# A change to a kernel

A Trainium2 kernel in Tile. Each change is traced through the code before it is run; then its result is given, and at the end why.

## The inputs

From the reference program:

~~~python
D_MODEL = 1024
BATCH = 1
SEQ = 1024
DEPTH = 2
N_MIXERS = 2
CONV_EXPAND = 2
CONV_WIDTH = D_MODEL * CONV_EXPAND
CONV_K = 3
HEAD_DIM = 64
HEADS_PER_GROUP = D_MODEL // HEAD_DIM
DILATED_GROUPS = ((128, 1), (512, 4), (2048, 16))
N_GROUPS = len(DILATED_GROUPS)
ATTN_WIDTH = HEADS_PER_GROUP * HEAD_DIM
QKV_COLS = N_GROUPS * 3 * ATTN_WIDTH
BLOCK = 128
N_BUCKETS = 32
MAX_DISTANCE = 2048
EPS = 1e-6
N_CONV_LAYERS = (DEPTH + 1) // 2
N_ATTN_LAYERS = DEPTH // 2
kernel_name = "hybrid_shortconv_dilated_attn_trunk"
_drawn_inputs = setup_inputs
def setup_inputs(seed: int = 0) -> dict:
    key = jax.random.key(seed)
    ks = jax.random.split(key, 12)
    f32 = jnp.float32
    nc, na = N_CONV_LAYERS, N_ATTN_LAYERS
    x = jax.random.normal(ks[0], (BATCH, SEQ, D_MODEL), f32)
    conv_norm = 1.0 + 0.1 * jax.random.normal(ks[1], (nc, D_MODEL), f32)
    conv_w_in = jax.random.normal(ks[2], (nc, D_MODEL, 4 * CONV_WIDTH), f32) * D_MODEL ** -0.5
    conv_w = jax.random.normal(ks[3], (nc, CONV_K, CONV_WIDTH), f32) * CONV_K ** -0.5
    conv_w_out = jax.random.normal(ks[4], (nc, CONV_WIDTH, D_MODEL), f32) * CONV_WIDTH ** -0.5
    attn_norm = 1.0 + 0.1 * jax.random.normal(ks[5], (na, D_MODEL), f32)
    attn_w_in = jax.random.normal(ks[6], (na, D_MODEL, QKV_COLS + ATTN_WIDTH), f32) * D_MODEL ** -0.5
    attn_q_gain = 1.0 + 0.1 * jax.random.normal(ks[7], (na, N_GROUPS, HEAD_DIM), f32)
    attn_k_gain = 1.0 + 0.1 * jax.random.normal(ks[8], (na, N_GROUPS, HEAD_DIM), f32)
    attn_w_out = jax.random.normal(ks[9], (na, ATTN_WIDTH, D_MODEL), f32) * ATTN_WIDTH ** -0.5
    rel_bias = 0.5 * jax.random.normal(ks[10], (N_BUCKETS, N_GROUPS * HEADS_PER_GROUP), f32)
    return {"x": x, "conv_norm": conv_norm, "conv_w_in": conv_w_in, "conv_w": conv_w,
            "conv_w_out": conv_w_out, "attn_norm": attn_norm, "attn_w_in": attn_w_in,
            "attn_q_gain": attn_q_gain, "attn_k_gain": attn_k_gain, "attn_w_out": attn_w_out,
            "rel_bias": rel_bias}
def setup_inputs(seed=0):
    import zlib
    import numpy as np
    out = dict(_drawn_inputs(seed))
    spreads = {}
    factors = {'attn_norm': 4.017, 'attn_q_gain': 8.0, 'attn_k_gain': 8.0}
    for name, (base, spread) in spreads.items():
        noise = np.random.default_rng([zlib.crc32(name.encode()), seed]).standard_normal(out[name].shape)
        drawn = base * np.exp(spread * noise) if base else spread * noise
        out[name] = __import__('jax').numpy.asarray(drawn.astype(out[name].dtype))
    for name, factor in factors.items():
        out[name] = (out[name] * factor).astype(out[name].dtype)
    return out
~~~

## The kernel

This version passes the check below. Parts that the changes do not touch are left out, as marked.

~~~python
import math
from contextlib import ExitStack
import numpy as np
import concourse.bass as bass
import concourse.tile as tile
from concourse import mybir
from concourse._compat import with_exitstack
F32 = mybir.dt.float32
F32R = mybir.dt.float32r
I32 = mybir.dt.int32
AF = mybir.ActivationFunctionType
OP = mybir.AluOpType
AX = mybir.AxisListType
PSUM = bass.MemoryType.PSUM
DRAM = bass.MemoryType.DRAM
P = 128
D = 1024
S = 1024
KT = D // P
HALF = 512
PAD = 64
E = 2048
NE = E // P
H = 16
HP = H // 2
G = 3
EPS = 1e-6
NEG = -1.0e30
@with_exitstack
def trunk(ctx: ExitStack, tc: tile.TileContext, a, out):
    nc = tc.nc
    consts = ctx.enter_context(tc.tile_pool(name="consts", bufs=1))
    dram = ctx.enter_context(tc.tile_pool(name="dram", bufs=1, space=DRAM))
    even = ctx.enter_context(tc.tile_pool(name="even", bufs=1, side="right"))
    nc.gpsimd.memset(even.tile([P, 8], F32, name="even"), 0.0)
    later = []
    def const(name, shape):
        t = consts.tile(shape, F32, name=name)
        later.append((t, name))
        return t
    def load_consts():
        for t, name in later:
            nc.sync.dma_start(t, a[name])
    def raw_row(src):
        raw = wp.tile([P, 1024], F32, name="wraw", tag="wraw", bufs=2)
        nc.sync.dma_start(raw, src)
        return raw
    def rsqrt(pool, src, n, name, y=None):
        if y is None:
            y = pool.tile([P, n], F32, name=name, tag=name)
        t = pool.tile([P, n], F32, name=name + "t", tag=name + "t")
        nc.vector.tensor_scalar(y.bitcast(I32), src.bitcast(I32), -0.5, 1597463007.0, op0=OP.mult, op1=OP.add)
        for _ in range(3):
            nc.vector.tensor_tensor(t, y, y, op=OP.mult)
            nc.vector.scalar_tensor_tensor(t, t, -0.5, src, op0=OP.mult, op1=OP.mult)
            nc.vector.scalar_tensor_tensor(y, t, 1.5, y, op0=OP.add, op1=OP.mult)
        return y
    g1 = consts.tile([P, KT], F32, name="conv_norm")
    nc.sync.dma_start(g1, a["conv_norm"])
    ident = const("ident", [P, P])
# ... lines 61 to 64 left out
    ng1 = consts.tile([P, KT], F32, name="ng1")
    ng2 = consts.tile([P, KT], F32, name="ng2")
    nc.vector.tensor_scalar(ng1, g1, -1.0, None, op0=OP.mult)
    ones = consts.tile([P, 1], F32, name="ones")
    nc.gpsimd.memset(ones, 1.0)
    ms2 = consts.tile([P, 8], F32, name="ms2")
    rtok = consts.tile([P, 8], F32, name="rtok")
    er2 = consts.tile([P, 32], F32, name="er2")
    sqacc = consts.tile([P, S], F32, name="sqacc")
    def mean_square(pool, acc, ps, n, view):
        for j in range(n):
            nc.tensor.matmul(ps[:, j:j + 1], view(acc, j), ones, start=True, stop=True)
    def stats(hf, pool, tmp):
        h4 = slice(4 * hf, 4 * hf + 4)
        ps = pool.tile([P, HALF], F32, name="st", tag="st")
        mean_square(tmp, sqacc, ps, 4, lambda t, j: t[:, hf * HALF + j * P:hf * HALF + (j + 1) * P])
        nc.vector.tensor_scalar(ms2[:, h4], ps[:, :4], 1.0 / D, EPS, op0=OP.mult, op1=OP.add)
        rsqrt(tmp, ms2[:, h4], 4, "rt", rtok[:, h4])
    def spread(hf, src, pool):
        cs = slice(hf * HALF, hf * HALF + HALF)
        pb = pool.tile([P, HALF], F32, name="st", tag="st")
        for j in range(4):
            b = hf * 4 + j
            nc.tensor.transpose(pb[:, j * P:(j + 1) * P], src[:, b:b + 1].to_broadcast([P, P]), ident)
        if src is rtok:
            nc.scalar.activation(R1[:, cs], pb, AF.Copy)
        else:
            mt = ftile()
            mc = mt.rearrange("p (c q) -> p c q", q=32)
            nc.vector.transpose(mc, pb.rearrange("p (c q) -> p c q", q=32))
            nc.vector.tensor_scalar(er2[:, hf * 16:(hf + 1) * 16], mc[:, :, 0], 8.0 * EPS, None, op0=OP.mult)
    R1 = sqacc
    x1d = dram.tile([KT, P, S], F32, name="x1d")
    vecd = dram.tile([G, H, 512], F32, name="vecd")
    sk0 = dram.tile([H, P * 385], F32, name="sk0")
    sk1 = dram.tile([H, P * 385], F32, name="sk1")
    sk2 = dram.tile([H, P * 257], F32, name="sk2")
    qkd = dram.tile([HP, G, 2, P, S], F32, name="qkd")
    vd = dram.tile([HP, G, 2, P, HALF], F32, name="vd")
    zd = dram.tile([HP, P, S], F32, name="zd")
    nld = dram.tile([HP, S, 2, 4], F32, name="nld")
    fd = dram.tile([HP, G, 2, S], F32, name="fd")
    ydc = dram.tile([2, NE, P, HALF], F32, name="ydc")
    def half(hf):
        return slice(hf * HALF, hf * HALF + HALF)
    def blk(t, g, b):
        if g == 0:
            return t[:, b * P:(b + 1) * P]
        if g == 1:
            return t.rearrange("p (n s c) -> p c n s", n=2, c=4)[:, b // 2, b % 2]
        return t[:, b * P:(b + 1) * P]
    with tc.tile_pool(name="wq", bufs=1) as wq, tc.tile_pool(name="sle", bufs=1) as sle, \
            tc.tile_pool(name="sl", bufs=1) as sl, \
            tc.tile_pool(name="fp", bufs=1, side="right") as fp, \
            tc.tile_pool(name="pp", bufs=3, space=PSUM) as pp, tc.tile_pool(name="cps", bufs=4, space=PSUM) as cps, tc.tile_pool(name="cst", bufs=1, space=PSUM) as cst:
        R2 = sqacc
        B, X = {}, {}
        def block(slot):
            pool = sle if slot in "ef" else sl
            return pool.tile([P, 4, 2, HALF], F32R, name="blk" + slot, tag="blk" + slot)
        def ftile():
            t = fp.tile([P, HALF], F32, name="f", tag="f", bufs=12)
            return t
        def gtile():
            t = cp.tile([P, HALF], F32, name="g", tag="g", bufs=3)
            return t
        def raw_w(src, parts=1):
            t = wq.tile([P, 1024], F32, name="wr", tag="wr", bufs=2)
            for c in range(parts):
                cs = slice(c * 1024 // parts, (c + 1) * 1024 // parts)
                nc.sync.dma_start(t[:, cs], src[:, cs])
            return t
        def split_w(src):
            t = wq.tile([P, 2, HALF], F32R, name="ws", tag="ws", bufs=8)
            nc.scalar.activation(t[:, 0], src, AF.Copy)
            nc.vector.tensor_tensor(t[:, 1], src, t[:, 0].bitcast(F32), op=OP.subtract)
            return t
# ... lines 142 to 159 left out
        def square(hf, kt):
            cs = slice(hf * HALF, hf * HALF + HALF)
            xt = X[hf, kt]
            if kt == 0:
                nc.scalar.activation(sqacc[:, cs], xt, AF.Square)
            else:
                nc.scalar.activation(xt, xt, AF.Square)
                nc.vector.tensor_tensor(sqacc[:, cs], sqacc[:, cs], xt, op=OP.add)
        def mixed(T):
            def x_tile(hf, kt):
                t = ftile()
                nc.sync.dma_start(t, a["x"][hf, kt])
                return t
            def put(n, i, t):
                if i == 0:
                    T[n] = block(" dcef"[n])
                nc.scalar.activation(T[n][:, i, 0], t, AF.Copy)
                nc.vector.tensor_tensor(T[n][:, i, 1], t, T[n][:, i, 0].bitcast(F32), op=OP.subtract)
# ... lines 178 to 194 left out
        def row_stats(hf):
            cs = slice(hf * HALF, hf * HALF + HALF)
            ps = cst.tile([P, HALF], F32, name="st", tag="st")
            mean_square(cp, sqacc, ps, 4, lambda t, j: t[:, hf * HALF + j * P:hf * HALF + (j + 1) * P])
            ms = cp.tile([P, 4], F32, name="ms", tag="ms")
            nc.vector.tensor_scalar(ms, ps[:, :4], 1.0 / D, EPS, op0=OP.mult, op1=OP.add)
            rts[hf] = rsqrt(cp, ms, 4, "rt")
        def row_spread(hf):
            cs = slice(hf * HALF, hf * HALF + HALF)
            rt = rts[hf]
            pb = cst.tile([P, HALF], F32, name="st", tag="st")
            for j in range(4):
                nc.tensor.transpose(pb[:, j * P:(j + 1) * P], rt[:, j:j + 1].to_broadcast([P, P]), ident)
            nc.scalar.activation(R[:, cs], pb, AF.Copy)
            nc.scalar.activation(R2[:, cs], R[:, cs], AF.Square)
        def tables(v):
# ... lines 211 to 215 left out
            def use():
                pv = cst.tile([P, HALF], F32, name="st", tag="st")
                nc.tensor.matmul(pv[:H], rel[:, v * H:(v + 1) * H], oh, start=True, stop=True)
                vs = ftile()[:H]
                nc.scalar.activation(vs, pv[:H], AF.Copy)
                nc.gpsimd.dma_start(vecd[v], vs)
            return use
        def skew(v, h0):
            sk, w = ((sk0, 384), (sk1, 384), (sk2, 256))[v]
            tc.keep_in_program_order(
                nc.gpsimd.dma_start(sk[h0:h0 + 4].rearrange("h (i m) -> i h m", m=w + 1)[:, :, :w],
                                    vecd[v, h0:h0 + 4][None, :, :w].to_broadcast([P, 4, w])))
        def prepare(s1_, s2_):
# ... lines 229 to 231 left out
            def mix(x, y, op):
                t = wq.tile([P, HALF], F32, name="sr", tag="sr", bufs=3)
                nc.gpsimd.tensor_tensor(t, x, y, op=op)
                return t
# ... lines 236 to 252 left out
            yield w
        def product(ps, w, b, new, end):
            for k in range(4):
                ws = slice(k * P, k * P + P)
                nc.tensor.matmul(ps, w[:, 0, ws], b[:, k, 0], start=new and k == 0, stop=False,
                                 skip_group_check=not new)
                nc.tensor.matmul(ps, w[:, 0, ws], b[:, k, 1], start=False, stop=False, skip_group_check=not new)
                nc.tensor.matmul(ps, w[:, 1, ws], b[:, k, 0], start=False, stop=end and k == 3,
                                 skip_group_check=not new)
        def copied(ps):
            t = ftile()
            nc.scalar.activation(t, ps, AF.Copy)
            return t
        def added(ps, m):
            nc.vector.tensor_tensor(m, ps, m, op=OP.add)
            return m
# ... lines 269 to 285 left out
        with tc.tile_pool(name="rp", bufs=1, side="right") as rp, tc.tile_pool(name="cp", bufs=2, side="right") as cp, \
                tc.manual_schedule(engines={mybir.EngineType.PE}):
            R = rp.tile([P, S], F32, name="R")
            rel = cp.tile([33, G * H], F32, name="rel", tag="rel", bufs=1)
            VB, US, TS, SZ = {}, {}, {}, {}
            def vb_of(e):
                if e not in VB:
                    VB[e] = cp.tile([P, 2 + S], F32, name="vb", tag="vb")
                    nc.gpsimd.memset(VB[e][:, 0:2], 0.0)
                return VB[e]
            def gate_z(e, hf, z):
                nc.scalar.activation(z, z, AF.Silu)
                nc.gpsimd.tensor_tensor(z, z, R[:, half(hf)], op=OP.mult)
                SZ[e, hf] = z
            def taps(e, hf):
                t = gtile()
                o, vb = hf * HALF, VB[e]
                nc.scalar.activation(t, vb[:, o:o + HALF], AF.Copy, scale=cw[:, e, 0:1])
                nc.vector.scalar_tensor_tensor(t, vb[:, o + 1:o + 1 + HALF], cw[:, e, 1:2], t, op0=OP.mult, op1=OP.add)
                nc.vector.scalar_tensor_tensor(t, vb[:, o + 2:o + 2 + HALF], cw[:, e, 2:3], t, op0=OP.mult, op1=OP.add)
                TS[e, hf] = t
            def close(e, hf, b):
                t = TS[e, hf]
                nc.vector.tensor_tensor(t, b, t, op=OP.mult)
                nc.gpsimd.tensor_tensor(t, t, SZ[e, hf], op=OP.mult)
                nc.gpsimd.dma_start(ydc[hf, e], t)
            W = {}
            def products(k, hf, pool=cps):
                ps = pool.tile([P, HALF], F32, name="pp", tag="pp")
                for kt in range(KT):
                    w, b = W[k][kt // 4], B[kt // 4, hf]
                    ws = slice(kt % 4 * P, kt % 4 * P + P)
                    nc.tensor.matmul(ps, w[:, 0, ws], b[:, kt % 4, 0], start=(kt == 0), stop=False)
                    nc.tensor.matmul(ps, w[:, 0, ws], b[:, kt % 4, 1], start=False, stop=False)
                    nc.tensor.matmul(ps, w[:, 1, ws], b[:, kt % 4, 0], start=False, stop=(kt == KT - 1))
                return ps
# ... lines 322 to 335 left out
            def plain_w(e, k, parts):
                r = raw_w(a["conv_w_in"][e, k], parts)
                W[k] = [split_w(r[:, :HALF]), split_w(r[:, HALF:])]
# ... lines 339 to 374 left out
            def pair(n, w):
                e, pr = pairs[n]
                v = {}
                def p1():
                    v["x"] = pp.tile([P, HALF], F32, name="pp", tag="pp")
                    product(v["x"], w[1], B[0, 0], True, True)
                    v["m1"] = copied(v["x"])
                def p2():
                    z = cps.tile([P, HALF], F32, name="pp", tag="pp")
                    product(z, w[2], B[1, 0], True, True)
                    c11 = added(z, v["m1"])
                    if pr == 0:
                        nc.gpsimd.tensor_tensor(c11, c11, R2[:, half(0)], op=OP.mult)
                        US[e, 0] = c11
                    else:
                        nc.gpsimd.tensor_tensor(c11, c11, R[:, half(0)], op=OP.mult)
                        gate_z(e, 0, c11)
                def p6():
                    product(v["x"], w[6], T[2], False, True)
                    v["u2"] = copied(v["x"])
                def p5():
                    v["z"] = cps.tile([P, HALF], F32, name="pp", tag="pp")
                    product(v["z"], w[5], T[1], True, True)
                def p7():
                    product(v["x"], w[7], T[3], False, True)
                    v["c22"] = added(v["z"], copied(v["x"]))
                def p4():
                    product(v["x"], w[4], T[4], False, True)
                    if pr == 0:
                        nc.vector.tensor_tensor(vb_of(e)[:, 2:2 + HALF], v["x"], US[e, 0], op=OP.mult)
                        taps(e, 0)
                    else:
                        close(e, 0, v["x"])
                def p3():
                    product(v["z"], w[3], B[1, 1], False, True)
                    c12 = added(v["z"], v["u2"])
                    if pr == 0:
                        nc.gpsimd.tensor_tensor(c12, c12, R2[:, half(1)], op=OP.mult)
                        nc.vector.tensor_tensor(vb_of(e)[:, 2 + HALF:2 + S], v["c22"], c12, op=OP.mult)
                        taps(e, 1)
                    else:
                        nc.gpsimd.tensor_tensor(c12, c12, R[:, half(1)], op=OP.mult)
                        gate_z(e, 1, c12)
                        close(e, 1, v["c22"])
                return {1: p1, 2: p2, 3: p3, 4: p4, 5: p5, 6: p6, 7: p7}
            use = {}
            def between(n, at):
                e, pr = pairs[n]
                if at or pr:
                    return
                if 3 <= e < 6:
                    use.pop(e - 3)()
                if 2 <= e < 5:
                    use[e - 2] = tables(e - 2)
                if e >= 4:
                    skew((e - 4) // 4, 4 * ((e - 4) % 4))
            strassen([[a["conv_w_in"][e, 2 * pr + i] for i in range(2)] for e, pr in pairs], pair, between,
                     lambda: next(mix))
        with tc.tile_pool(name="ev", bufs=1, side="right", reuse_waits="tile") as ev, tc.tile_pool(name="xb", bufs=1, side="right", reuse_waits="tile") as xb, \
                tc.tile_pool(name="sm", bufs=2, side="right", reuse_waits="tile") as sm, \
                tc.manual_schedule(engines={mybir.EngineType.PE}):
            nc.gpsimd.memset(ev.tile([P, PAD], F32, name="even2", tag="even2"), 0.0)
            nc.vector.tensor_scalar(ng2, g2, -1.0, None, op0=OP.mult)
            Y, part = {}, {}
            def parts_of(dst, i, src, scale=None):
                hi, lo = dst[:, i, 0], dst[:, i, 1]
                if scale is None:
                    nc.scalar.activation(hi, src, AF.Copy)
                    nc.vector.tensor_tensor(lo, src, hi.bitcast(F32), op=OP.subtract)
                else:
                    nc.scalar.activation(hi, src, AF.Copy, scale=scale)
                    nc.vector.scalar_tensor_tensor(lo, src, scale, hi.bitcast(F32), op0=OP.mult, op1=OP.subtract)
            def load_y(hf, q):
                Y[hf, q] = block(("abcd", "gabc")[hf][q])
                for i in range(4):
                    y = ftile()
                    nc.sync.dma_start(y, ydc[hf, 4 * q + i])
                    parts_of(Y[hf, q], i, y)
            def out_w(dt, c):
                r = raw_w(a["conv_w_out"][dt, c], 2)
                return [split_w(r[:, :HALF]), split_w(r[:, HALF:])]
            def x1_tile(hf, kt):
                t = ftile()
                nc.sync.dma_start(t, x1d[kt, :, half(hf)])
                return t
            B, T, V1, V3 = {}, {}, {}, {}
            WO, ps = {}, {}
            def chunk(hf, dt, q):
                if q == 0:
                    ps[dt] = pp.tile([P, HALF], F32, name="pp", tag="pp")
                w, b = WO[dt, q // 2][q % 2], Y[hf, q]
                for k in range(4):
                    ws = slice(k * P, k * P + P)
                    nc.tensor.matmul(ps[dt], w[:, 0, ws], b[:, k, 0], start=(q == k == 0), stop=False)
                    nc.tensor.matmul(ps[dt], w[:, 0, ws], b[:, k, 1], start=False, stop=False)
                    nc.tensor.matmul(ps[dt], w[:, 1, ws], b[:, k, 0], start=False, stop=(q == k == 3))
            def row(hf, dt):
# ... lines 472 to 489 left out
                else:
                    if i == 0:
                        T[2] = xb.tile([P, 4, 2, HALF], F32R, name="xb", tag="xb")
# ... lines 493 to 503 left out
            def next_half(q):
                if q == 0:
                    load_y(1, 0)
                    for dt in order[:2]:
                        WO[dt, 0] = out_w(dt, 0)
                else:
                    load_y(1, q)
# ... lines 511 to 546 left out
            def sources(p):
                if p[0] == "qk":
                    return [a["wqk"][p[1], p[2], i] for i in range(2)]
                if p[0] == "v":
                    return [a["wv"][units[p[1] + i]] for i in range(2)]
                return [a["wz"][p[1] + i] for i in range(2)]
            space = {}
            def spare():
                if not space:
                    space["t"] = block("c").rearrange("p a b c -> p (a b c)").bitcast(F32)
                return space["t"]
            def out_tile(which):
                return spare()[:, 2 * S + which * S:3 * S + which * S]
            due = {}
            def pair(n, w):
# ... lines 562 to 564 left out
                def got(col, hf, t, ps=None):
                    cs = half(hf)
                    if kind == "qk":
# ... lines 568 to 570 left out
                        if "st" not in u:
                            u["st"] = sm.tile([P, 2, 32], F32, name="st", tag="st")
                        sq = ftile()
                        nc.scalar.activation(sq, t, AF.Square)
                        nc.vector.tensor_reduce(out=u["st"][:, col, hf * 16:(hf + 1) * 16],
                                                in_=sq.rearrange("p (c q) -> p c q", q=32), op=OP.add, axis=AX.X,
                                                apply_transpose=True)
# ... lines 578 to 593 left out
                def norm():
                    pst = cst.tile([P, HALF], F32, name="st", tag="st")
                    nc.tensor.matmul(pst[:, :64], swap, u["st"].rearrange("p w c -> p (w c)"), start=True, stop=True)
                    ag = sm.tile([P, 2, 32], F32, name="ag", tag="ag", bufs=1)
# ... lines 598 to 621 left out
                def turn(col, q):
                    hp, g = units[p[1] + col]
                    vt = spare()[:, col * S:col * S + S]
                    if q:
                        pv = cps.tile([P, 4, P], F32, name="pp", tag="pp")
                    else:
                        pv = cst.tile([P, 4, P], F32, name="st", tag="st")
# ... lines 629 to 641 left out
                def p1():
                    v["x"] = pp.tile([P, HALF], F32, name="pp", tag="pp")
                    product(v["x"], w[1], B[0, 0], True, True)
                    v["m1"] = copied(v["x"])
                def p2():
                    z = cps.tile([P, HALF], F32, name="pp", tag="pp")
                    product(z, w[2], B[1, 0], True, True)
                    got(0, 0, added(z, v["m1"]))
                def p6():
                    product(v["x"], w[6], T[2], False, True)
                    v["u2"] = copied(v["x"])
                def p5():
                    v["z"] = cps.tile([P, HALF], F32, name="pp", tag="pp")
                    product(v["z"], w[5], T[1], True, True)
                def p7():
                    product(v["x"], w[7], T[3], False, True)
                    got(1, 1, added(v["z"], copied(v["x"])))
                def p4():
                    product(v["x"], w[4], T[4], False, True)
                    got(1, 0, None, v["x"])
                def p3():
                    product(v["z"], w[3], B[1, 1], False, True)
                    got(0, 1, added(v["z"], v["u2"]))
                return {1: p1, 2: p2, 3: p3, 4: p4, 5: p5, 6: p6, 7: p7}
            def between(n, at):
                if 7 * n + at in rest:
                    for f, i in rest[7 * n + at]:
                        f(i)
                if n == 1 and at == 0:
                    stats(1, cst, sm)
                elif n == 1 and at == 4:
                    spread(1, rtok, cst)
                elif n == 1 and at == 6:
                    spread(1, ms2, cst)
                for f in due.pop((n, at), ()):
                    f()
            def third(i):
                if i == 0:
                    T[3] = block("g")
                parts_of(T[3], i, V3[i])
            def fourth(i):
                if i == 0:
                    T[4] = block("a")
                t, kt = x1_tile(0, i + 4), i + 4
                nc.vector.scalar_tensor_tensor(t, t, g2[:, kt:kt + 1], V1[i], op0=OP.mult, op1=OP.subtract)
                parts_of(T[4], i, t)
            def lower(i):
                if i == 0:
                    B[1, 1] = block("b")
                parts_of(B[1, 1], i, x1_tile(1, i + 4), g2[:, i + 4:i + 5])
            rest = {0: [(third, 0), (third, 1)], 1: [(third, 2)], 2: [(third, 3)], 3: [(fourth, 0), (fourth, 1)],
                    4: [(fourth, 2)], 5: [(fourth, 3), (lower, 0)], 6: [(lower, 1), (lower, 2)], 7: [(lower, 3)]}
            strassen([sources(p) for p in pairs], pair, between, lambda: None)
            for n in range(len(pairs), len(pairs) + 2):
                for at in range(7):
                    for f in due.pop((n, at), ()):
                        f()
    wp = ctx.enter_context(tc.tile_pool(name="wp", bufs=4, reuse_waits="tile"))
    with tc.tile_pool(name="sp", bufs=1, space=PSUM) as sp, tc.tile_pool(name="ptp", bufs=2, space=PSUM) as ptp, \
            tc.tile_pool(name="opp", bufs=2, space=PSUM) as opp, tc.tile_pool(name="pp1", bufs=1, space=PSUM) as pp1, \
            tc.tile_pool(name="fbp", bufs=2, reuse_waits="tile") as fbp, \
            tc.tile_pool(name="ap", bufs=2, reuse_waits="tile") as ap, \
            tc.tile_pool(name="sm", bufs=2, reuse_waits="tile") as sm, \
            tc.manual_schedule(engines={getattr(mybir.EngineType, e)
                                        for e in ("PE", "DVE", "Activation", "Pool", "SP")}):
        def parts_tile():
            t = ap.tile([P, 2, S], F32R, name="y2", tag="y2", bufs=7)
            return t
        QK, VS, SZ, y2, part = {}, {}, {}, {}, {}
        acc = [ap.tile([P, S], F32, name="acc", tag=f"acc{dt}", bufs=1) for dt in range(KT)]
        def loads(hp, g):
            QK[hp, g] = [ap.tile([P, S], F32, name="qk", tag="qk", bufs=6) for _ in range(2)]
            for i in range(2):
                nc.sync.dma_start(QK[hp, g][i], qkd[hp, g, i])
            if g == 2:
                SZ[hp] = ap.tile([P, S], F32, name="sz", tag="sz", bufs=2)
                nc.sync.dma_start(SZ[hp], zd[hp])
        def load_v(hp, g):
            VS[hp, g] = ap.tile([P, 8, P], F32, name="V", tag="V", bufs=3)
            for q in range(2):
                nc.sync.dma_start(VS[hp, g][:, 4 * q:4 * q + 4].rearrange("p a b -> p (a b)"), vd[hp, g, q])
        banks = [sp.tile([P, 4, P], F32, name="ps", tag=f"ps{i}") for i in range(3)]
        for t in banks:
            nc.vector.memset(t, 0.0)
        turns = [0]
        def scores():
            turns[0] += 1
            return banks[turns[0] % 3]
        O = {}
        flip = [0]
        def copy(dst, src, s):
            flip[0] += 1
            if s == 0 and flip[0] % 4 == 1:
                nc.vector.tensor_copy(dst, src)
            else:
                nc.scalar.activation(dst, src, AF.Copy)
        def attention(hp, g):
            u = {}
            lo, up = slice(0, 64), slice(64, 128)
            def prefetch():
                bt = []
                sk, w = ((sk0, 384), (sk1, 384), (sk2, 256))[g]
                for s in range(2):
                    b0 = ap.tile([P, 256], F32, name="bt", tag="bt", bufs=6)
                    rows = sk[2 * hp + s, 127:127 + P * w].rearrange("(i m) -> i m", m=w)
                    if g == 2:
                        for hs in (lo, up):
                            nc.sync.dma_start(b0[hs, :64], rows[:64, :64])
                    else:
                        nc.sync.dma_start(b0, rows[:, :256])
                    bt.append(b0)
                u["bt"] = bt
            def begin():
                u["nl"] = sm.tile([P, 8, 4], F32, name="nl", tag="nl", bufs=3)
            def nml(j, s):
                return u["nl"][:, j, s:s + 1], u["nl"][:, j, 2 + s:3 + s]
            def make(js, first):
                c, xs, pts = [], [], []
                def A():
                    if first:
                        begin()
                    q, k = QK[hp, g]
                    ps = [scores() for _ in range(2)]
                    todo = []
                    flat = [t.rearrange("p a b -> p (a b)") for t in ps]
                    for n, j in enumerate(js) if g == 2 else ():
                        for h in range(2):
                            cols = slice((8 * h + j) * 64, (8 * h + j) * 64 + 64)
                            for s, hs in enumerate((lo, up)):
                                nc.tensor.matmul(flat[s][64 * h:64 * h + 64, n * 64:n * 64 + 64], q[hs, cols],
                                                 k[hs, cols], start=True, stop=True)
                        todo.append((slice(n * 64, n * 64 + 64), j, slice(0, 64)))
                        if n % 2 == 0:
                            c.append((n // 2, j, 2 * j, True, True))
                    for n, j in enumerate(js) if g < 2 else ():
                        alone = j == 0 if g == 0 else j < 4
                        x0, nk = 2 * n, 1 if alone else 2
                        b = 2 * (j % 4) + j // 4 if g == 1 else j
                        vb = [b] if alone else [b - 1, b]
                        kv = slice(vb[0] * P, (b + 1) * P)
                        for s, hs in enumerate((lo, up)):
                            out_ = ps[s][:, x0:x0 + nk].rearrange("p a b -> p (a b)")
                            if alone:
                                nc.tensor.matmul(out_, q[hs, b * P:(b + 1) * P], k[hs, kv], start=True, stop=True)
                        if not alone:
                            for h in range(2):
                                for s, hs in enumerate((lo, up)):
                                    nc.tensor.matmul(ps[s][64 * h:64 * h + 64, x0:x0 + 2].rearrange("p a b -> p (a b)")
                                                     [:, 64 * h:64 * h + 192],
                                                     q[hs, b * P + 64 * h:b * P + 64 * h + 64],
                                                     k[hs, kv.start + 64 * h:kv.start + 64 * h + 192],
                                                     start=True, stop=True)
                        todo.append((slice(x0 * P, (x0 + nk) * P), j, slice(0 if nk == 2 else 128, 256)))
                        c.extend((x0 + i, j, vb[i], i == 0, i == nk - 1) for i in range(nk))
                    for s in range(2):
                        xs.append(ap.tile([P, 4, P], F32, name="xs", tag="xs", bufs=6))
                        for cols, j, bs in todo:
                            nm, L = nml(j, s)
                            x = xs[s].rearrange("p a b -> p (a b)")[:, cols]
                            nc.vector.tensor_tensor_reduce(out=x, in0=flat[s][:, cols],
                                                           in1=u["bt"][s][:, bs], op0=OP.add, op1=OP.min, scale=-1.0,
                                                           scalar=3e38, accum_out=nm)
                            nc.scalar.activation(x, x, AF.Exp, bias=nm, scale=-1.0, accum_out=L)
                def B():
                    n = len(c)
                    for s in range(2):
                        pt = ptp.tile([P, 4, P], F32, name="pt", tag="pt")
                        for i in range(n):
                            nc.tensor.transpose(pt[:, i], xs[s][:, c[i][0]], ident)
                        pts.append(ap.tile([P, 4, P], F32, name="pts", tag="pts", bufs=6))
                        copy(pts[s][:, :n], pt[:, :n], s)
                def C():
                    for q in ((0, 1) if g == 2 else (js[0] // 4,)):
                        if js[0] == 0 or (g < 2 and js[0] == 4):
                            u["po", q] = opp.tile([P, HALF], F32, name="po", tag="po")
                    V = VS[hp, g]
                    for i, (x, j, vb, f, l) in enumerate(c):
                        for a in range(2) if g == 2 else ():
                            for s, hs in enumerate((lo, up)):
                                for h in range(2):
                                    rows = slice(64 * h, 64 * h + 64)
                                    nc.tensor.matmul(u["po", h][hs, (vb + a) * 64:(vb + a) * 64 + 64],
                                                     V[rows, vb + a, hs], pts[s][rows, i, 64 * a:64 * a + 64],
                                                     start=True, stop=True)
                        for s, hs in enumerate((lo, up)) if g < 2 else ():
                            po = u["po", j // 4][hs]
                            po = po.rearrange("p (s c) -> p c s", c=4) if g == 1 else \
                                po.rearrange("p (b t) -> p b t", b=4)
                            nc.tensor.matmul(po[:, j % 4], V[:, vb, hs], pts[s][:, i], start=f, stop=l)
                    if js[-1] == 7 or (g < 2 and js[-1] == 3):
                        for q in ((0, 1) if g == 2 else (js[0] // 4,)):
                            finish(q)
                return [A, B, C]
            def finish(q):
                if q == 0:
                    O[hp, g] = ap.tile([P, S], F32, name="o", tag="o", bufs=5)
                if g == 2:
                    nc.vector.tensor_copy(O[hp, g].rearrange("p (i a h r) -> p h r a i", a=2, h=2, r=4)[:, q],
                                          u["po", q].rearrange("p (r a i) -> p r a i", r=4, a=2))
                else:
                    nc.vector.tensor_copy(O[hp, g][:, half(q)], u["po", q])
            def store():
                if g == 2:
                    u["ml"] = sm.tile([P, 8, 2, 4], F32, name="ml", tag="ml", bufs=1)
                    for a, hs in enumerate((lo, up)):
                        nc.gpsimd.dma_start(u["ml"][hs], nld[hp].rearrange("(i a r) g e -> a i r g e", a=2, r=8)[a])
                elif g == 0:
                    nc.gpsimd.dma_start(nld[hp, :, 0].rearrange("(b t) e -> t b e", b=8), u["nl"])
                else:
                    for n in range(2):
                        nc.gpsimd.dma_start(nld[hp, :, 1].rearrange("(n s c) e -> n s c e", n=2, c=4)[n],
                                            u["nl"][:, 4 * n:4 * n + 4])
            def weights():
                ml = u["ml"]
                nm = u["nl"][:, :, 0:2]
                f = sm.tile([P, 8, 3, 2], F32, name="f", tag="f", bufs=1)
                mx = sm.tile([P, 8, 1, 2], F32, name="mx", tag="mx", bufs=1)
                nc.vector.tensor_tensor(mx[:, :, 0], ml[:, :, 0, 0:2], ml[:, :, 1, 0:2], op=OP.min)
                nc.vector.tensor_tensor(mx[:, :, 0], mx[:, :, 0], nm, op=OP.min)
                nc.vector.tensor_tensor(f[:, :, 0:2], mx.to_broadcast([P, 8, 2, 2]), ml[:, :, :, 0:2], op=OP.subtract)
                nc.vector.tensor_tensor(f[:, :, 2], mx[:, :, 0], nm, op=OP.subtract)
                nc.scalar.activation(f, f, AF.Exp)
                u["f"] = f, mx
            def shares():
                ml = u["ml"]
                L = u["nl"][:, :, 2:4]
                f, mx = u["f"]
                den = sm.tile([P, 8, 3, 2], F32, name="den", tag="den", bufs=1)
                fo = u["fo"] = sm.tile([P, 3, 2, 8], F32, name="fo", tag="fo", bufs=1)
                nc.vector.tensor_tensor(den[:, :, 0:2], f[:, :, 0:2], ml[:, :, :, 2:4], op=OP.mult)
                nc.vector.tensor_tensor(den[:, :, 2], f[:, :, 2], L, op=OP.mult)
                nc.vector.tensor_tensor(den[:, :, 0], den[:, :, 0], den[:, :, 1], op=OP.add)
                nc.vector.tensor_tensor(mx[:, :, 0], den[:, :, 0], den[:, :, 2], op=OP.add)
                nc.vector.reciprocal(mx, mx)
                nc.vector.tensor_tensor(fo.rearrange("p w s r -> p r w s"), f, mx.to_broadcast([P, 8, 3, 2]), op=OP.mult)
            def store_shares():
                for a, hs in enumerate((lo, up)):
                    nc.gpsimd.dma_start(fd[hp].rearrange("w s (i a r) -> a i w s r", a=2, r=8)[a], u["fo"][hs])
            def spread(w):
                fb = u["fb", w] = fbp.tile([P, S], F32, name="fb", tag="fb") if w else sqacc
                for s, hs in enumerate((lo, up)):
                    nc.gpsimd.dma_start(fb[hs], fd[hp, w, s][None, :].to_broadcast([64, S]))
            def scale(w):
                nc.vector.tensor_tensor(O[hp, w], O[hp, w], u["fb", w], op=OP.mult)
            def add(w):
                nc.gpsimd.tensor_tensor(O[hp, 1], O[hp, 1], O[hp, w], op=OP.add)
            def gate():
                nc.vector.tensor_tensor(SZ[hp], O[hp, 1], SZ[hp], op=OP.mult)
            def high():
                y2[hp] = parts_tile()
                nc.scalar.activation(y2[hp][:, 0], SZ[hp], AF.Copy)
            def low():
                nc.vector.tensor_tensor(y2[hp][:, 1], SZ[hp], y2[hp][:, 0].bitcast(F32), op=OP.subtract)
            def wide():
                for w in (2, 1, 0):
                    t = u["wide", w] = ap.tile([P, S], F32, name="qk", tag="qk", bufs=6)
                    t = t.rearrange("p (r s d) -> p r s d", r=8, s=2)
                    src = u["fo"][:, w].rearrange("p s r -> p r s")[:, :, :, None].to_broadcast([P, 8, 2, 64])
                    if w == 1:
                        nc.scalar.activation(t, src, AF.Copy)
                    else:
                        nc.vector.tensor_copy(t, src)
            def spread_last(hf):
                for w in (2, 1, 0):
                    fb = u["fb", w] = scores().rearrange("p a b -> p (a b)")
                    mine = ident.rearrange("p (a h i) -> p h a i", a=2, h=2)[:, hf]
                    for r in range(8):
                        nc.tensor.matmul(fb.rearrange("p (i a r) -> p r a i", a=2, r=8)[:, r],
                                         u["wide", w][:, r * P:r * P + P], mine, start=True, stop=True)
            def last(hf, i):
                h, z = half(hf), SZ[hp][:, half(hf)]
                if i == 0:
                    for w in (2, 1, 0):
                        nc.vector.tensor_tensor(O[hp, w][:, h], O[hp, w][:, h], u["fb", w], op=OP.mult)
                elif i == 1:
                    for w in (2, 0):
                        nc.vector.tensor_tensor(O[hp, 1][:, h], O[hp, 1][:, h], O[hp, w][:, h], op=OP.add)
                    nc.vector.tensor_tensor(z, O[hp, 1][:, h], z, op=OP.mult)
                    if hf == 0:
                        y2[hp] = [ap.tile([P, S], F32R, name="qk", tag="qk", bufs=6) for _ in range(2)]
                    nc.scalar.activation(y2[hp][0][:, h], z, AF.Copy)
                else:
                    nc.vector.tensor_tensor(y2[hp][1][:, h], z, y2[hp][0][:, h].bitcast(F32), op=OP.subtract)
            steps = []
            for q in range(2):
                for js in ([[2 * q, 2 * q + 4, 2 * q + 1, 2 * q + 5]] if g == 2 else
                           [[4 * q, 4 * q + 1], [4 * q + 2, 4 * q + 3]]):
                    st = make(js, not steps)
                    steps.append({lag: [f] for lag, f in zip((0, LB, LC), st)})
            end = steps[-1]
            end.setdefault(0 if g == 2 else 1, []).append(store)
            if g == 2:
                if hp == HP - 1:
                    steps[-2][3] = steps[-2].pop(LC)
                    end[3] = end.pop(LC)
                    todo = [(2, shares), (2, wide), (3, lambda: spread_last(0)), (3, lambda: last(0, 0)),
                            (3, lambda: last(0, 1))]
                    ending.update(turn=end.pop(LB)[0], weights=weights, spread=spread_last, last=last)
                else:
                    todo = [(LB, weights), (3, shares), (3, store_shares), (3, lambda: spread(2)),
                            (3, lambda: spread(1)), (3, lambda: spread(0)), (8, lambda: scale(2)),
                            (9, lambda: scale(1)), (9, lambda: add(2)), (10, lambda: scale(0)),
                            (10, lambda: add(0)), (12, gate), (12, high), (13, low)]
                for lag, f in todo:
                    end.setdefault(lag, []).append(f)
            return steps, prefetch
        LB, LC = 2, 4
        LD = 13
        W, ending = {}, {}
        def dense(ps, kts, dt, hf, first, last):
            ws, cs = slice(dt * P, dt * P + P), half(hf)
            for kt in kts:
                whi, wlo = W[kt][:, 0], W[kt][:, 1]
                hi, lo = y2[kt] if kt == HP - 1 else (y2[kt][:, 0], y2[kt][:, 1])
                nc.tensor.matmul(ps, whi[:, ws], hi[:, cs], start=first and kt == kts[0], stop=False)
                nc.tensor.matmul(ps, whi[:, ws], lo[:, cs], start=False, stop=False)
                nc.tensor.matmul(ps, wlo[:, ws], hi[:, cs], start=False, stop=last and kt == kts[-1])
        raws = {}
        def fetch(kt):
            raws[kt] = raw_row(a["wo"][kt])
        def split(kt):
            W[kt] = parts_tile()
            nc.scalar.activation(W[kt][:, 0], raws[kt], AF.Copy)
        def split_low(kt):
            nc.vector.tensor_tensor(W[kt][:, 1], raws[kt], W[kt][:, 0].bitcast(F32), op=OP.subtract)
        def residual(dt, hf):
            nc.sync.dma_start(acc[dt][:, half(hf)], x1d[dt, :, half(hf)])
        def bank(name):
            if name in ("pd", "po"):
                return (pp1 if name == "pd" else opp).tile([P, HALF], F32, name=name, tag=name)
            t = scores() if name == "ps" else ptp.tile([P, 4, P], F32, name=name, tag=name)
            return t.rearrange("p a b -> p (a b)")
        sums = []
        def some(kts, dt, hf, name):
            ps = bank(name)
            dense(ps, kts, dt, hf, True, True)
            sums.append((ps, acc[dt][:, half(hf)]))
        def add_sums():
            while sums:
                ps, x = sums.pop(0)
                nc.vector.tensor_tensor(x, ps, x, op=OP.add)
        steps, at = [], {}
        for un in units:
            st, prefetch = attention(*un)
            at[un] = len(steps), prefetch
            steps += st
        begins, extra = {}, {}
        for un, (k, prefetch) in at.items():
            begins.setdefault(max(-1, k - 6), []).extend([prefetch, lambda un=un: loads(*un)])
        tiles = [(dt, hf) for hf in range(2) for dt in range(KT)]
        def when(k, f, *x):
            begins.setdefault(k, []).append(lambda: f(*x))
        for un, (k, prefetch) in at.items():
            when(max(0, k - 2), load_v, *un)
        for i, (dt, hf) in enumerate(tiles):
            when(6 + 2 * i, residual, dt, hf)
        for r in range(3):
            k0 = at[2 * r + 2, 0][0] + LD
            k = k0
            for i, (dt, hf) in enumerate(tiles):
                late = k >= len(steps)
                name = "pd" if not late else (("pd", "ps"), ("pd", "ps"), ("pd", "pt"), ("pt", "pd"))[
                    min(k - len(steps), 3)][i % 2]
                if i >= 14:
                    name = "po"
                extra.setdefault(k, []).append(lambda r=r, dt=dt, hf=hf, name=name:
                                               some((2 * r, 2 * r + 1), dt, hf, name))
                k += (i % 2 if i < 13 else 0) if late else 1
        for kt in range(KT):
            k = at[kt // 2 * 2 + 2, 0][0] + LD - 4 + kt % 2 if kt < 6 else len(steps) - 5 + kt % 2
            when(k - 4 - kt % 2, fetch, kt)
            when(k, split, kt)
            when(k + 1, split_low, kt)
        when(len(steps), ending["turn"])
        when(len(steps), ending["weights"])
        for f in begins.pop(-1):
            f()
        k = 0
        while k < len(steps) + LC - 1 or any(x >= k for x in extra):
            add_sums()
            for lag in (0, 1, LC, 3, *range(LC + 1, 15), LB):
                for f in steps[k - lag].get(lag, ()) if 0 <= k - lag < len(steps) else ():
                    f()
            for f in extra.get(k, ()):
                f()
            for f in begins.get(k, ()):
                f()
            k += 1
        def close(ps, dt, hf):
            x = acc[dt][:, half(hf)]
            nc.vector.tensor_tensor(x, ps, x, op=OP.add)
            nc.sync.dma_start(out[dt, :, half(hf)], x)
        last = ending["last"]
        add_sums()
        first = [(dt, hf, bank(name)) for (dt, hf), name in zip(tiles, ("pt", "pt", "po", "po", "pd"))]
        for dt, hf, ps in first:
            dense(ps, (6,), dt, hf, True, False)
        ending["spread"](1)
        last(1, 0)
        last(0, 2)
        for dt, hf, ps in first:
            dense(ps, (7,), dt, hf, False, True)
        last(1, 1)
        for dt, hf, ps in first[:2]:
            close(ps, dt, hf)
        last(1, 2)
        for dt, hf, ps in first[2:]:
            close(ps, dt, hf)
        for i, (dt, hf) in enumerate(tiles[5:]):
            ps = bank(("ps", "ps", "ps", "pt", "pt", "po", "po", "pd", "ps", "ps", "ps")[i])
            dense(ps, (6, 7), dt, hf, True, True)
            close(ps, dt, hf)
def t5_bucket(dist):
    d = np.maximum(dist, 1).astype(np.float32)
    large = 16 + (np.log(d / np.float32(16)) / np.float32(math.log(2048 / 16)) * np.float32(16)).astype(np.int32)
    return np.where(dist < 16, dist, np.minimum(large, 31))
def onehots():
    oh = np.zeros((G, 33, 512), np.float32)
    m = np.arange(512)
    n = 127 - m
    for v, (step, dil, ok) in enumerate([
            (255 - m, 1, m < 383),
            (255 - m, 4, m < 383),
            (n, 16, m < 255)]):
        ok = ok & (step >= 0) & (step <= 128)
        row = np.where(ok, t5_bucket(np.clip(step, 0, 128) * dil), 32)
        oh[v, row, m] = 1.0
    return oh
def blocks(w, kt, n):
    k, c = w.shape
    return np.ascontiguousarray(w.reshape(k // (kt * P), kt, P, c // n, n).transpose(3, 0, 2, 1, 4)
                                .reshape(c // n, k // (kt * P), P, kt * n))
def kernel(x, conv_norm, conv_w_in, conv_w, conv_w_out, attn_norm, attn_w_in, attn_q_gain, attn_k_gain, attn_w_out,
# ... lines 1075 to 1086 left out
    arrays = {
# ... lines 1088 to 1097 left out
        "gain": f(np.tile(np.stack([np.asarray(attn_q_gain)[0], np.asarray(attn_k_gain)[0]], 1), (1, 1, 2))
                  .transpose(2, 0, 1)),
        "rel_bias": f(np.asarray(rel_bias)),
        "onehot": onehots(),
        "ident": np.eye(P, dtype=np.float32),
        "swap": sw,
    }
    nc = bacc.Bacc("TRN2", target_bir_lowering=False, num_devices=1)
    args = {n: nc.dram_tensor(f"in_{n}", v.shape, mybir.dt.from_np(v.dtype), kind="ExternalInput").ap()
            for n, v in arrays.items()}
    o = nc.dram_tensor("out_x", (KT, P, S), F32, kind="ExternalOutput").ap()
    with tile.TileContext(nc, schedule_with_timeline_sim=True) as tc:
        trunk(tc, args, o)
    r = run_bass_kernel_spmd(nc, [{f"in_{n}": v for n, v in arrays.items()}], core_ids=[0])
    return f(r.results[0]["out_x"].reshape(D, S).T).reshape(1, S, D)
~~~

## The check

Each version is built for the chip and then run in the instruction-level simulator with its race detector on. The run must end, and the outputs must be finite and agree with the reference within bounds. A version can fail by a data race, a semaphore race, a deadlock, NaN or inf, wrong values, a read of memory that it has not written, or a refusal by the build. The simulator fills memory that was never written with NaN and refuses most reads of bytes that still belong to an earlier tile. Tile gives a tile its slot at its first write; tiles of one tag take their slots in the order in which the code first writes them, while other ready work may be reordered; a deadlock over slots is found when the kernel is built.

## Change 1, to the kernel above

~~~diff
--- before.py
+++ after.py
@@ -756,7 +756,7 @@
             def nml(j, s):
                 return u["nl"][:, j, s:s + 1], u["nl"][:, j, 2 + s:3 + s]
             def make(js, first):
-                c, xs, pts = [], [], []
+                c, xs, pts, exps = [], [], [], []
                 def A():
                     if first:
                         begin()
@@ -798,10 +798,13 @@
                         for cols, j, bs in todo:
                             nm, L = nml(j, s)
                             x = xs[s].rearrange("p a b -> p (a b)")[:, cols]
+                            exps.append((x, nm, L))
                             nc.vector.tensor_tensor_reduce(out=x, in0=flat[s][:, cols],
                                                            in1=u["bt"][s][:, bs], op0=OP.add, op1=OP.min, scale=-1.0,
                                                            scalar=3e38, accum_out=nm)
-                            nc.scalar.activation(x, x, AF.Exp, bias=nm, scale=-1.0, accum_out=L)
+                def E():
+                    for x, nm, L in exps:
+                        nc.scalar.activation(x, x, AF.Exp, bias=nm, scale=-1.0, accum_out=L)
                 def B():
                     n = len(c)
                     for s in range(2):
@@ -831,7 +834,7 @@
                     if js[-1] == 7 or (g < 2 and js[-1] == 3):
                         for q in ((0, 1) if g == 2 else (js[0] // 4,)):
                             finish(q)
-                return [A, B, C]
+                return [A, B, C, E]
             def finish(q):
                 if q == 0:
                     O[hp, g] = ap.tile([P, S], F32, name="o", tag="o", bufs=5)
@@ -902,17 +905,28 @@
                     else:
                         nc.vector.tensor_copy(t, src)
             def spread_last(hf):
-                for w in (2, 1, 0):
-                    fb = u["fb", w] = scores().rearrange("p a b -> p (a b)")
-                    mine = ident.rearrange("p (a h i) -> p h a i", a=2, h=2)[:, hf]
+                b0, b1, b2 = (scores().rearrange("p a b -> p (a b)") for _ in range(3))
+                for w in (2, 1):
                     for r in range(8):
-                        nc.tensor.matmul(fb.rearrange("p (i a r) -> p r a i", a=2, r=8)[:, r],
-                                         u["wide", w][:, r * P:r * P + P], mine, start=True, stop=True)
+                        for a, b in enumerate((b0, b1)):
+                            hs = slice(64 * a + 32 * hf, 64 * a + 32 * hf + 32)
+                            nc.tensor.transpose(b.rearrange("p (w i r) -> p w r i", w=2, r=8)[:, w - 1, r],
+                                                u["wide", w][hs, r * P:r * P + P], ident[hs, hs])
+                mine = ident.rearrange("p (a h i) -> p h a i", a=2, h=2)[:, hf]
+                for r in range(8):
+                    nc.tensor.matmul(b2.rearrange("p (i a r) -> p r a i", a=2, r=8)[:, r],
+                                     u["wide", 0][:, r * P:r * P + P], mine, start=True, stop=True)
+                u["fb", 0] = b2
+                for w in (2, 1):
+                    u["fb", w] = [b.rearrange("p (w i r) -> p w i r", w=2, r=8)[:, w - 1] for b in (b0, b1)]
             def last(hf, i):
                 h, z = half(hf), SZ[hp][:, half(hf)]
                 if i == 0:
-                    for w in (2, 1, 0):
-                        nc.vector.tensor_tensor(O[hp, w][:, h], O[hp, w][:, h], u["fb", w], op=OP.mult)
+                    for w in (2, 1):
+                        for a, b in enumerate(u["fb", w]):
+                            o = O[hp, w][:, h].rearrange("p (i a r) -> p a i r", a=2, r=8)[:, a]
+                            nc.vector.tensor_tensor(o, o, b, op=OP.mult)
+                    nc.vector.tensor_tensor(O[hp, 0][:, h], O[hp, 0][:, h], u["fb", 0], op=OP.mult)
                 elif i == 1:
                     for w in (2, 0):
                         nc.vector.tensor_tensor(O[hp, 1][:, h], O[hp, 1][:, h], O[hp, w][:, h], op=OP.add)
@@ -927,7 +941,7 @@
                 for js in ([[2 * q, 2 * q + 4, 2 * q + 1, 2 * q + 5]] if g == 2 else
                            [[4 * q, 4 * q + 1], [4 * q + 2, 4 * q + 3]]):
                     st = make(js, not steps)
-                    steps.append({lag: [f] for lag, f in zip((0, LB, LC), st)})
+                    steps.append({lag: [f] for lag, f in zip((0, LB, LC, "exps"), st)})
             end = steps[-1]
             end.setdefault(0 if g == 2 else 1, []).append(store)
             if g == 2:
@@ -1022,6 +1036,8 @@
             for lag in (0, 1, LC, 3, *range(LC + 1, 15), LB):
                 for f in steps[k - lag].get(lag, ()) if 0 <= k - lag < len(steps) else ():
                     f()
+            for f in steps[k].get("exps", ()) if k < len(steps) else ():
+                f()
             for f in extra.get(k, ()):
                 f()
             for f in begins.get(k, ()):
~~~

### Trace

1. The hunks in order.
   - `make`: a list `exps` is added beside `c, xs, pts`.
   - `A`: the Exp on ScalarE is taken out. `(x, nm, L)` is appended to `exps`, and a new `E` issues the Exps. This touches tag `xs` (6 slots) and tag `nl` (3 slots).
   - `return [A, B, C, E]`.
   - `spread_last`: three score banks are taken. `w` = 2, 1 go through transposes of 32 rows into `b0`, `b1`; `w` = 0 stays a matmul into `b2`.
   - `last`, i = 0: four multiplies by part-bank views plus one by `b2`.
   - `steps.append`: a fourth key `"exps"`.
   - main loop: `steps[k]["exps"]` runs after the lags and before `extra` and `begins`.

2. Python names. `zip((0, LB, LC, "exps"), st)` pairs 0→A, 2→B, 4→C, "exps"→E. The lag loop only asks for integers, so E is not called twice. The `if k < len(steps) else ()` covers the whole `for` expression, so `steps[k]` is not indexed past the end. E unpacks its own tuples, so there is no late binding of `x`. The names `a` and `b` in `spread_last` and `last` are local to those functions, neither of which uses the input dict `a`. This closes.

3. Does every reader of an Exp result still come after E? Step k runs A(k), then lag 1, lag 4 and so on, B(k-2), then E(k).
   - B(k) runs in trip k+2 and reads `xs[s][:, c[i][0]]`; E(k) ran two trips earlier.
   - For g < 2, `store` has lag 1 and reads all of `u["nl"]` in trip end+1, after E(end) in trip end.
   - For g = 2, `store` has lag 0, before E(end), but it only loads `nld` into `ml`; `u["nl"]` is not read there.
   - `weights` reads columns 0:2, which the vector reduce in A writes.
   - `shares` reads L at lag 3, or at lag 2 for the last pair.
   
   All follow E.

4. The last unit. With N = `len(steps)`, the end step is N-1. E(N-1) runs in trip N-1. `ending["turn"]`, which is B of that step, runs from `begins` in trip N, then `weights`. `shares` and `wide` run in trip N+1, and C, `spread_last(0)`, `last(0, 0)`, `last(0, 1)` in trip N+2. In trip N-2, E(N-2) precedes B(N-2) in trip N. Closed by `when(len(steps), ending["turn"])`.

5. Can the delayed Exp close a slot cycle? All five engines are in manual order.
   - `xs`: A(k) takes two slots. At A(k+2) the tiles of k, k+1, k+2 are live, six in all. A(k+3) needs those of k, whose last readers are the transposes of B(k) at the end of trip k+2, earlier on PE.
   - ScalarE in trip k has its share of the copies of B(k-2), then E(k). Those copies need transposes that need E(k-2), already earlier on ScalarE.
   - PE in trip k has, among other work, A(k), C(k-4), B(k-2); none of these needs E(k).
   - `nl`: the reduce still writes first. A g = 2 tile lives to end+3, the next unit's begins at end+1, and the one after no earlier than end+3. Three slots hold this.
   
   Every wait points backwards in program order, so no cycle forms.

6. The Exp and the reduce share bytes: the reduce writes `x` and `nm` on VectorE, then E reads them on ScalarE. E still goes through the same tiles, so Tile records the dependency and puts the semaphore in. The score bank is read only by the reduce, so its next use does not depend on E.

7. `spread_last` shapes. `u["wide", w]` is a [128, 1024] F32 tile; the stored value is the flat tile, since `t` is rearranged only afterwards. For a = 0, 1 and hf = 0, `hs` is 0:32 and 64:96; for hf = 1 it is 32:64 and 96:128. The input is [32, 128], the identity `ident[hs, hs]` is [32, 32], and the output is [128, 32]. The bank view `p (w i r)` with w = 2, r = 8 gives i = 32: 2·32·8 = 512. `[:, w - 1, r]` is [128, 32] at a step of 8 fp32. At r = 7, w = 2 the last element is 256 + 31·8 + 7 = 511. In bounds.

8. Same values as before? The old matmul gave column (i, a, r) = `wide[64a + 32hf + i, r*128 + c]`, since `mine` picks ident columns (a, hf, i). The transposes put that same number into `b_a` at (w-1, i, r). In `last`, `O[hp, w][:, h].rearrange("p (i a r) -> p a i r", a=2, r=8)[:, a]` is [128, 32, 8] over (i, r), and `b` is [128, 32, 8] over (i, r). Middle case hf = 1, a = 1, i = 5, r = 3: both name wide row 101 and half column 5·16 + 8 + 3 = 91. The halves a = 0 and 1 cover all 512 columns. `w` = 0 keeps its old layout. Values agree.

9. Is the PE operand legal? Both operands start at the same partition, 0, 32, 64 or 96. The Trainium skill (TensorE: Matmul & The Clock Gate) lists those four as the row tile positions, matched to the operands' start. Input, identity and output are all fp32; the paired-slot writing of transposes concerns 1- and 2-byte elements only, so the step of 8 is safe. Start 96 is the least ordinary operand, and whether the builder adds a narrower rule is not visible.

10. Two row tiles in one bank? The Trainium skill (PSUM — Partial Sum Buffer) warns that TensorE writes from different row tiles of one tiling mode into one bank × quadrant collide; Tile only gives PE queue order there. For hf = 0, `b0` gets only rows 0:32 and `b1` only rows 64:96; alternating a alternates the bank. `b2` gets only K = 128 matmuls. Between hf = 0 and hf = 1 the multiplies of `last(0, 0)` read all three banks, so the new tile position waits on VectorE. Earlier "ps" sums of trips N and N+1 are read by `add_sums()` at the start of the next trip. Closed by `for a, b in enumerate((b0, b1))`, which ties row tile to bank.

11. Accumulation bits: each transpose overwrites and each matmul has `start=True, stop=True`. A clear of bits leaves data, so `w` = 2 columns survive the `w` = 1 transposes. Nothing in `spread_last` accumulates in these banks.

12. Bank turnover: three successive `scores()` calls are three different indices mod 3. `spread_last(1)` comes after `last(0, 0)`. Later `bank("ps")` matmuls overwrite after `last(1, 0)` has read them, held by the write-after-read dependency. The multiplies take one PSUM input and one SBUF input in place over identical addresses, which is legal on VectorE.

13. Weighing. No fault was met. The riskiest new access is the transposes of `u["wide", w][hs, ...]` from two row tiles, closed by giving each `a` its own bank; the residual doubt is the start at partition 96. The delayed Exp is closed by B having lag 2. The forecast is a pass.

Verdict before the run: it passes the check (chance of passing: 86 in 100).

### Result

The version passed the check.

## Why change 1 passed

A near version failed with a data race:

~~~text
PsumBankConflict: PSUM bank conflict (core 0): PE WRITE(ps_13329) and the earlier PE WRITE(ps_13329) both use PSUM bank 1, partitions 0-31, and nothing orders them: the earlier instruction is PE instruction #9255 and engine PE is only synchronized with PE instructions through #9231. PSUM collision: two Tensor Engine matmuls from different row tiles (stationary operands at SBUF partitions 0 and 64, tiling mode 32x128) write the same PSUM bank quadrant (partitions 0-127 and 0-127) without ordering. The PE array runs different row tiles of one tiling mode concurrently; on trn2 this is NRT error 1004 (PSUM_COLLISION) at 4 or more fp32 columns per matmul and silently wrong sums at 1-2 columns.
[cut]
~~~

From that version to this one (the hunks that bear on the fault; one other is left out):

~~~diff
--- before.py
+++ after.py
@@ -905,17 +905,27 @@
                     else:
                         nc.vector.tensor_copy(t, src)
-            def spread_last(hf, a):
-                hs = slice(64 * a + 32 * hf, 64 * a + 32 * hf + 32)
-                for w in (2, 1, 0):
-                    if a == 0:
-                        u["fb", w] = scores().rearrange("p a b -> p (a b)")
+            def spread_last(hf):
+                b0, b1, b2 = (scores().rearrange("p a b -> p (a b)") for _ in range(3))
+                for w in (2, 1):
                     for r in range(8):
-                        nc.tensor.transpose(u["fb", w].rearrange("p (i a r) -> p a r i", a=2, r=8)[:, a, r],
-                                            u["wide", w][hs, r * P:r * P + P], ident[hs, hs])
+                        for a, b in enumerate((b0, b1)):
+                            hs = slice(64 * a + 32 * hf, 64 * a + 32 * hf + 32)
+                            nc.tensor.transpose(b.rearrange("p (w i r) -> p w r i", w=2, r=8)[:, w - 1, r],
+                                                u["wide", w][hs, r * P:r * P + P], ident[hs, hs])
+                mine = ident.rearrange("p (a h i) -> p h a i", a=2, h=2)[:, hf]
+                for r in range(8):
+                    nc.tensor.matmul(b2.rearrange("p (i a r) -> p r a i", a=2, r=8)[:, r],
+                                     u["wide", 0][:, r * P:r * P + P], mine, start=True, stop=True)
+                u["fb", 0] = b2
+                for w in (2, 1):
+                    u["fb", w] = [b.rearrange("p (w i r) -> p w i r", w=2, r=8)[:, w - 1] for b in (b0, b1)]
             def last(hf, i):
                 h, z = half(hf), SZ[hp][:, half(hf)]
                 if i == 0:
-                    for w in (2, 1, 0):
-                        nc.vector.tensor_tensor(O[hp, w][:, h], O[hp, w][:, h], u["fb", w], op=OP.mult)
+                    for w in (2, 1):
+                        for a, b in enumerate(u["fb", w]):
+                            o = O[hp, w][:, h].rearrange("p (i a r) -> p a i r", a=2, r=8)[:, a]
+                            nc.vector.tensor_tensor(o, o, b, op=OP.mult)
+                    nc.vector.tensor_tensor(O[hp, 0][:, h], O[hp, 0][:, h], u["fb", 0], op=OP.mult)
                 elif i == 1:
                     for w in (2, 0):
@@ -939,6 +949,6 @@
                     steps[-2][3] = steps[-2].pop(LC)
                     end[3] = end.pop(LC)
-                    todo = [(2, shares), (2, wide), (3, lambda: spread_last(0, 0))]
-                    end["pieces"] = [lambda: spread_last(0, 1), lambda: last(0, 0), lambda: last(0, 1)]
+                    todo = [(2, shares), (2, wide), (3, lambda: spread_last(0)), (3, lambda: last(0, 0)),
+                            (3, lambda: last(0, 1))]
                     ending.update(turn=end.pop(LB)[0], weights=weights, spread=spread_last, last=last)
                 else:
@@ -1031,6 +1041,4 @@
             for f in extra.get(k, ()):
                 f()
-            for f in steps[k - 3].get("pieces", ()) if 0 <= k - 3 < len(steps) else ():
-                f()
             for f in begins.get(k, ()):
                 f()
~~~

The easiest place to break was PE writing one score bank from two row tiles. For `hf` = 0 the transposes read `u["wide", w]` at partitions 0 and 64. `for a, b in enumerate((b0, b1))` gives each `a` its own bank, so `b0` receives only the tile at 0 and `b1` only the tile at 64. `b2` receives only full-height matmuls. The banks take the tiles at 32 and 96 only in `spread_last(1)`, after the multiplies of `last(0, 0)` have read them.

The near version wrote `[:, a, r]` of one `u["fb", w]` bank for both values of `a`. It put `spread_last(0, 1)` later, under `"pieces"`, but that leaves only PE queue order. Its message names stationary operands at SBUF partitions 0 and 64 in tiling mode 32x128, which among the writers of the score banks fits only the 32-row `spread_last(0, 0)` and `spread_last(0, 1)` transposes, and says PE is synchronized only through #9231 while the earlier write is #9255.

The deciding rule, in the message and the Trainium skill's PSUM page alike: different row tiles of one tiling mode may not write the same bank and quadrant at once, and software must order them. The move of Exp into `E` holds because `B` runs in a later trip: at lag 2, or one trip on for the last step, whose `B` is `ending["turn"]`.

The trace in hindsight. The forecast was right. Step 10 decided it, tying row tile to bank by `for a, b in enumerate((b0, b1))`; the near version's message confirms that as the real risk. The `B` at lag 2 of steps 3 and 13 leaves out the last step, whose `B` runs one trip after its `E`, as step 4 says. The result settles, for this builder and simulator, step 9's doubt about a 32-row operand starting at partition 96, and steps 3 to 5 on the delayed Exp; behaviour on a chip is not run. Step 5's unit order rests on left-out lines, though its bound of three `nl` slots uses only the shortest unit, two steps. No second fault was named.

To carry over. When a full-height TensorE matmul is split into transposes of partition slices, list the stationary start partitions that write each PSUM bank. Different row tiles of one tiling mode need separate banks or quadrants, or a real wait or an explicit drain between them, since the detector does not count other matmuls placed between them on the queue as ordering them.
